# A change to a kernel

A Trainium2 kernel in Tile. Each change is traced through the code before it is run; then its result is given, and at the end why.

## The inputs

From the reference program:

~~~python
D_MODEL = 1024
BATCH = 1
SEQ = 1024
DEPTH = 2
DEC_BATCH = 8
DEC_SEQ = 8
PAST_LEN = 1024
PAGE_SIZE = 128
N_EVEN = (DEPTH + 1) // 2
N_ODD = DEPTH // 2
EPS = 1e-6
A_HEADS = 4
A_DK = 64
A_DV = 128
A_WIDTH = A_HEADS * A_DV
A_QK = A_HEADS * A_DK
A_GATE_RANK = 16
A_GATE_NORM = 16.0
A_CHUNK = 64
B_WIDTH = D_MODEL // 2
B_CONV = 31
EVEN_IN = 2 * A_QK + A_WIDTH + A_GATE_RANK + A_WIDTH + 2 * B_WIDTH
EVEN_OUT = A_WIDTH + B_WIDTH
C_PATTERNS = ((128, 1), (512, 4), (2048, 16))
C_GROUPS = len(C_PATTERNS)
C_HEADS = 4
C_DH = 64
C_QKV = 3 * C_GROUPS * C_HEADS * C_DH
C_WIDTH = C_HEADS * C_DH
C_QBLOCK = 128
D_GROUPS = 4
D_DH = 64
D_WIDTH = D_GROUPS * D_DH
D_CHUNK = 128
ODD_IN = C_QKV + 2 * D_WIDTH
ODD_OUT = C_WIDTH + D_WIDTH
N_BUCKETS = 32
MAX_DIST = 2048
D_FF = 2816
FFN_CONV = 3
kernel_name = "hybrid_gla_conformer_dilated_gmlp_step"
~~~

The reference program's inputs, by name, type and shape:

~~~text
x_prompt: float32 [1, 1024, 1024]
x_sample: float32 [8, 8, 1024]
state_gla: float32 [1, 8, 4, 64, 128]
state_conv_b: float32 [1, 8, 30, 512]
cache_c_w128: float32 [1, 8, 128, 2, 4, 64]
cache_c_w512: float32 [1, 8, 512, 2, 4, 64]
cache_c_w2048: float32 [1, 8, 1024, 2, 4, 64]
state_ffn_conv: float32 [2, 8, 2, 5632]
norm_pre_mix: float32 [2, 1024]
norm_post_mix: float32 [2, 1024]
norm_pre_ffn: float32 [2, 1024]
norm_post_ffn: float32 [2, 1024]
w_in_even: float32 [1, 1024, 2576]
w_gate2: float32 [1, 16, 256]
b_gate: float32 [1, 256]
gla_norm: float32 [1, 128]
conv_b_w: float32 [1, 31, 512]
conv_b_b: float32 [1, 512]
ln_b_g: float32 [1, 512]
ln_b_b: float32 [1, 512]
w_out_even: float32 [1, 1024, 1024]
w_in_odd: float32 [1, 1024, 2816]
rel_bias: float32 [32, 12]
sgu_ln_g: float32 [1, 256]
sgu_ln_b: float32 [1, 256]
sgu_w: float32 [1, 4, 128, 128]
sgu_b: float32 [1, 4, 128]
w_out_odd: float32 [1, 512, 1024]
w_up: float32 [2, 1024, 5632]
ffn_dw_w: float32 [2, 3, 5632]
ffn_dw_b: float32 [2, 5632]
w_down: float32 [2, 2816, 1024]
~~~

## The kernel

This version passes the check below. Parts that the changes do not touch are left out, as marked.

~~~python
import math
from contextlib import ExitStack
import numpy as np
import concourse.bass as bass
import concourse.tile as tile
from concourse import mybir
F32 = mybir.dt.float32
F32R = mybir.dt.float32r
I8 = mybir.dt.int8
AF = mybir.ActivationFunctionType
ALU = mybir.AluOpType
AX = mybir.AxisListType
PSUM = bass.MemoryType.PSUM
DRAM = bass.MemoryType.DRAM
P = 128
D = 1024
KT = D // P
SEQ = 1024
DB = 8
DS = 8
NS = DB * DS
D_FF = 2816
NFF = D_FF // P
EPS = 1e-6
PATTERNS = ((128, 1), (512, 4), (2048, 16))
N_BUCKETS = 32
MAX_DIST = 2048
TABW = 384
NEG = -1.0e30
IN_NAMES = [
# ... lines 31 to 35 left out
OUT_SHAPES = [
# ... lines 37 to 42 left out
def t5_bucket(dist):
    max_exact = N_BUCKETS // 2
    dist = np.asarray(dist)
    d32 = np.maximum(dist, 1).astype(np.float32)
    ratio = np.log(d32 / np.float32(max_exact)).astype(np.float32) / np.float32(math.log(MAX_DIST / max_exact))
    large = max_exact + (ratio * np.float32(N_BUCKETS - max_exact)).astype(np.int32)
    large = np.minimum(large, N_BUCKETS - 1)
    return np.where(dist < max_exact, dist, large)
def shape_constants():
# ... lines 52 to 55 left out
    m = []
    for lv in range(7):
        b = 1 << lv
        up = np.arange(P)[np.arange(P) % (2 * b) >= b][None, :]
        m.append((s // (2 * b) == up // (2 * b)) & (s % (2 * b) < b))
    c["c_lev"] = np.ascontiguousarray(np.stack(m, 1).astype(np.float32))
    c["c_tril"] = np.tril(np.ones((P, P), np.float32))
# ... lines 63 to 80 left out
        ch, hp, b, hd, a = x
# ... lines 82 to 94 left out
    c["c_oh"] = oh
    q = np.arange(32)[:, None] % DS
    k = np.arange(DS)[None, :]
    same, back = q == k, q - 4 == k
    c["c_nm"] = np.ascontiguousarray(np.stack([
        same.astype(np.float32), back.astype(np.float32),
        np.where(same | back, 0.0, NEG).astype(np.float32), np.where(same, 0.0, NEG).astype(np.float32)], 1))
    c["c_neg"] = neg
    return c
VB1, VB2, VQ = ("u", "glr", "q", "k", "v0"), ("v1", "r"), 12
A0 = 0
NV, LW, LQ = 0, 0, 6
HB, CB = 8, False
CH, CL, DH, DL = 16, 16, 0, 0
P1, P2, P3, P4, P5 = (16, 8), (0, 0), (0, 0), (0, 0), (0, 0)
SA, QS, QM, VW = 4, 16, 90, 0.4
PK = 1
SV = 3
LM = {(1, 0): 1, (1, 1): 1, (0, 0): 2}
class Half:
    def __init__(self, idx):
        self.i = idx
        self.t0 = 512 * idx
        self.ns = NS if idx else 0
        self.n = 512 + self.ns
        self.pieces = [(0, 288), (288, 288)] if idx else [(0, 512)]
        self.blocks = [(b * P, P) for b in range(4)] + ([(512, NS)] if idx else [])
class Kern:
    def __init__(self, ctx, tc, I, O):
        self.tc, self.nc, self.I, self.O = tc, tc.nc, I, O
        self.uid = 0
        pool = lambda name, **kw: ctx.enter_context(tc.tile_pool(name=name, **kw))
# ... lines 127 to 129 left out
        self.wp = pool("wp", bufs=3)
        self.ap = pool("ap", bufs=10)
        self.fp = pool("fp", bufs=2)
        self.np_ = pool("np", bufs=1)
        self.mp = pool("mp", bufs=2)
# ... lines 135 to 142 left out
    def nm(self, s):
        self.uid += 1
        return f"{s}_{self.uid}"
    def at(self, h, shape, dt=F32, name="a"):
        return self.ar[h.i].tile(shape, dt, tag="u", name=self.nm(name))
    def mt(self, shape, tag, dt=F32, bufs=None):
        return self.mp.tile(shape, dt, tag=tag, name=self.nm(tag), bufs=bufs)
    def wk(self, i, shape, dt=F32):
        return self.mp.tile(shape, dt, tag=f"w{i}", name=self.nm(f"w{i}"), bufs=1)
    def psm(self):
        return self.pm.tile([P, 512], F32, tag="m", name=self.nm("m"))
    def psn(self):
        return self.psm()
    def dram(self, shape, name):
        return self.dp.tile(shape, F32, tag=self.nm(name), name=self.nm(name))
    def dma(self, out, in_):
        self.nc.sync.dma_start(out, in_)
    def wdma(self, out, in_):
        self.nc.sync.dma_start(out, in_)
    def gdma(self, out, in_):
        self.nc.gpsimd.dma_start(out, in_)
    def tt(self, out, a, b, op):
        self.nc.vector.tensor_tensor(out=out, in0=a, in1=b, op=op)
    def stt(self, out, a, s, b, op0, op1):
        self.nc.vector.scalar_tensor_tensor(out=out, in0=a, scalar=s, in1=b, op0=op0, op1=op1)
    def ts(self, out, a, s1, s2, op0, op1):
        self.nc.vector.tensor_scalar(out=out, in0=a, scalar1=s1, scalar2=s2, op0=op0, op1=op1)
    def gts(self, out, a, s1, s2, op0=ALU.mult, op1=ALU.add):
        self.nc.gpsimd.tensor_scalar(out=out, in0=a, scalar1=s1, scalar2=s2, op0=op0, op1=op1)
    def acopy(self, out, in_, scale=1.0):
        self.nc.scalar.activation(out, in_, AF.Copy, scale=scale)
    def act(self, out, in_, func, **kw):
        self.nc.scalar.activation(out, in_, func, **kw)
    def copy(self, out, in_):
        self.rr += 1
        if self.rr % 2 or self.copy_act:
            self.acopy(out, in_)
        else:
            self.nc.vector.tensor_copy(out, in_)
    def tr(self, out, in_):
        k = in_.shape[0]
        self.nc.tensor.transpose(out, in_, self.ident[:k, :k])
    def mm(self, out, l, r, start, stop):
        self.nc.tensor.matmul(out, l, r, start=start, stop=stop)
    def rstd(self, out, in_, scale):
        p, n = out.shape
        self.ts(out, in_, scale, EPS, ALU.mult, ALU.add)
        self.nc.gpsimd.tensor_tensor(out=out, in0=out, in1=self.mhalf[:p, :n], op=ALU.pow)
    def during(self, gen, weight, products, wait=0):
        self.drain()
        self.bg, self.rate, self.acc, self.cnt, self.want = gen, weight / products, -wait * weight / products, 0.0, weight
    def pump(self, units):
        if self.bg is None:
            return
        self.acc += units * self.rate
        while self.acc > 0:
            w = next(self.bg, None)
            if w is None:
                self.bg = None
                return
            self.acc -= w
            self.cnt += w
    def drain(self):
        if self.bg is not None:
            k = self.cnt
            for w in self.bg:
                self.cnt += w
            self.bg = None
    @staticmethod
    def merge(*gens):
        gens = [[g, w, 0.0] for g, w in gens]
        while gens:
            e = min(gens, key=lambda e: e[2] / e[1])
            w = next(e[0], None)
            if w is None:
                gens.remove(e)
            else:
                e[2] += w
                yield w
    def consts(self):
        nc, I, cp = self.nc, self.I, self.cp
        self.ident = cp.tile([P, P], F32, name="ident")
        self.dma(self.ident, I["c_id"])
        self.ones = cp.tile([P, P], F32, name="ones")
        nc.vector.memset(self.ones, 1.0)
        self.mhalf = cp.tile([P, 8], F32, name="mhalf")
        nc.vector.memset(self.mhalf, -0.5)
    def vec_consts(self):
        nc, I, cp = self.nc, self.I, self.cp
# ... lines 232 to 241 left out
        ps = self.psm()
        self.tr(ps[:, :r0], rows[:r0, :])
        self.vec = cp.tile([P, r0], F32, name="vec")
        nc.vector.tensor_copy(self.vec, ps[:, :r0])
        self.lnh = cp.tile([P, 8], F32, name="lnh")
        c0 = self.col["ln_b_g"]
        self.ts(self.lnh, self.vec[:, c0:c0 + 8], 0.5, 0.0, ALU.mult, ALU.add)
        self.uhalo = cp.tile([P, 4, 30], F32, name="uhalo")
    def mix_consts(self):
        nc, I, cp = self.nc, self.I, self.cp
        self.lev = cp.tile([P, 7, 64], I8, name="lev")
        lf = self.at(self.halves[0], [P, 7, 64], name="lf")
        self.dma(lf, I["c_lev"])
        nc.vector.tensor_copy(self.lev, lf)
        self.bm = cp.tile([NS, DB], F32, name="bm")
        self.dma(self.bm, I["c_bm"])
        sel = cp.tile([P, 64 + P], F32, name="sel")
        self.dma(sel, I["c_sel"])
        self.sel, self.perm = sel[:, :64].rearrange("p (i j x) -> p i j x", i=2, j=2), sel[:, 64:]
        self.rm = cp.tile([P, 4], F32, name="rm")
        self.dma(self.rm, I["c_rm"])
        self.km = cp.tile([P, 4], F32, name="km")
# ... lines 264 to 266 left out
        ps = self.psm()
        for c in range(4):
            self.tr(ps[:, c * 31:(c + 1) * 31], cw[:, c * P:(c + 1) * P])
        self.cvw = cp.tile([P, 4, 31], F32, name="cvw")
        nc.vector.tensor_copy(self.cvw.rearrange("p a b -> p (a b)"), ps[:, :124])
        self.wg2 = cp.tile([32, 256], F32, name="wg2")
        for e in range(2):
            self.dma(self.wg2[16 * e:16 * e + 16, :], I["w_gate2"][0])
        self.dw = []
        for l in range(2):
            dw = cp.tile([P, 4, 2 * NFF], F32, name=f"dw{l}")
            for q in range(2):
# ... lines 279 to 284 left out
                self.tr(ps[:, :88], rw)
                nc.vector.tensor_copy(dw[:, 2 * q:2 * q + 2, :].rearrange("p a b -> p (a b)"), ps[:, :88])
            self.dw.append(dw)
        self.last2 = [cp.tile([P, 2 * NFF, 2], F32, name=f"last2_{l}") for l in range(2)]
        self.lastp = cp.tile([P, 2, 2 * NFF], F32, name="lastp")
        self.lasts = cp.tile([P, DB, 2, 2 * NFF], F32, name="lasts")
        self.fst = cp.tile([P, 2 * NFF, NS // 4], F32, name="fst")
    def v(self, name, k=0):
        c = self.col[name] + k
        return self.vec[:, c:c + 1]
    def chunk(self, w, k0, nk, c0, m):
        raw = self.wp.tile([P, 8, P], F32, tag="raw", name=self.nm("raw"), bufs=2)
        whi = self.wp.tile([P, 8, P], F32R, tag="whi", name=self.nm("whi"))
        wlo = self.wp.tile([P, 8, P], F32R, tag="wlo", name=self.nm("wlo"))
        with self.tc.high_priority(self.ahead):
            self.fill(raw, whi, wlo, w, k0, nk, c0, m)
        return whi, wlo
    def fill(self, raw, whi, wlo, w, k0, nk, c0, m):
        self.wdma(raw[:, :nk, :m], w[k0 * P:(k0 + nk) * P, c0:c0 + m].rearrange("(k p) m -> p k m", p=P))
        self.nw += 1
        if self.nw * self.hi_act % 16 < self.hi_act:
            self.acopy(whi[:, :nk, :m], raw[:, :nk, :m])
        else:
            self.gts(whi[:, :nk, :m], raw[:, :nk, :m], 1.0, 0.0)
        eng = self.nc.gpsimd if self.nw * self.lo_pool % 16 < self.lo_pool else self.nc.vector
        eng.tensor_tensor(out=wlo[:, :nk, :m], in0=raw[:, :nk, :m], in1=whi[:, :nk, :m].bitcast(F32),
                          op=ALU.subtract)
    def gemm(self, h, hs, w, k0, c0, m):
        nk = len(hs)
        whi, wlo = self.chunk(w, k0, nk, c0, m)
        ps = [self.pg.tile([P, 512], F32, tag="g", name=self.nm("g")) for _ in h.pieces]
        for k in range(nk):
            for j, (wt, e) in enumerate(((whi, 0), (whi, 1), (wlo, 0))):
                for q, (p0, pw) in enumerate(h.pieces):
                    self.mm(ps[q][:m, :pw], wt[:, k, :m], hs[k][e][:, p0:p0 + pw],
                            k == 0 and j == 0, k == nk - 1 and j == 2)
            if k % PK == PK - 1 or k == nk - 1:
                self.pump((k % PK + 1) / 8 * h.n / 512)
        return ps
    def gemm_narrow(self, h, hs, w, c0, m):
        raw = self.wp.tile([P, 8, P], F32, tag="raw", name=self.nm("raw"), bufs=2)
        wt = self.wp.tile([P, 8, P], F32R, tag="whi", name=self.nm("whi"))
        with self.tc.high_priority(self.ahead):
            self.fill(raw, wt, wt[:, :, m:], w, 0, KT, c0, m)
        ps = [self.pg.tile([P, 512], F32, tag="g", name=self.nm("g")) for _ in h.pieces]
# ... lines 330 to 336 left out
    def split(self, h, src, tag_pool=None):
        if tag_pool is None:
            hi = self.at(h, [P, h.n], F32R, "hi")
            lo = self.at(h, [P, h.n], F32R, "lo")
        else:
            hi = tag_pool.tile([P, h.n], F32R, tag="act", name=self.nm("hi"))
            lo = tag_pool.tile([P, h.n], F32R, tag="act", name=self.nm("lo"))
        self.acopy(hi, src)
        self.tt(lo, src, hi.bitcast(F32), ALU.subtract)
        return hi, lo
    def sq_add(self, h, ss, src, k):
        if k == 0:
            self.act(ss, src, AF.Square)
            return
        sq = self.np_.tile([P, h.n], F32, tag="sq", name=self.nm("sq"), bufs=1)
        self.act(sq, src, AF.Square)
        self.nc.gpsimd.tensor_tensor(out=ss, in0=ss, in1=sq, op=ALU.add)
    def new_ss(self, h):
        return self.np_.tile([P, h.n], F32, tag="ss", name=self.nm("ss"), bufs=2)
    def rms(self, h, src):
        r = self.np_.tile([P, 8], F32, tag="r", name=self.nm("r"), bufs=2)
        self.rstd(r[:, :4], src[:, :4], 1.0 / D)
        if h.ns:
            self.rstd(r[:NS, 4:5], src[:NS, 4:5], 1.0 / D)
        return r
    def rb(self, h, ss, r=None):
        nb = len(h.blocks)
# ... lines 364 to 368 left out
        rb = self.np_.tile([P, h.n], F32, tag="rb", name=self.nm("rb"), bufs=1)
        for part in ([0, 1, 2, 3], [4]):
# ... lines 371 to 373 left out
            for b in part:
                c0, sz = h.blocks[b]
                dg = self.np_.tile([P, P], F32, tag="dg", name=self.nm("dg"), bufs=2)
# ... lines 377 to 383 left out
    def pre_norm(self, h, xt, ss, name, l, r=None):
        out = []
        for _ in self.pre_steps(h, xt, ss, name, l, out, r):
            pass
        return out
    def pre_steps(self, h, xt, ss, name, l, out, r=None):
        rb = self.rb(h, ss, r)
        yield 1.0
        for k in range(KT):
            self.stt(xt[k], xt[k], self.v(name, l * KT + k), rb, ALU.mult, ALU.mult)
            out.append(self.split(h, xt[k]))
            yield 1.0
# ... lines 396 to 412 left out
    def load_x(self, h, xs, st):
        I = self.I
        xp = I["x_prompt"][0]
        rows = []
        r2 = self.np_.tile([P, 2, 8], F32, tag="r2", name=self.nm("r2"), bufs=1)
# ... lines 418 to 427 left out
        nb = len(h.blocks)
        for i, t in enumerate(rows):
            sz = h.blocks[i % nb][1]
            sq = self.np_.tile([P, 512], F32, tag="sq", name=self.nm("sq"), bufs=1)
            self.act(sq[:sz, :], t, AF.Square, accum_out=r2[:sz, i // nb, i % nb:i % nb + 1])
        yield 1.0
        r1 = self.np_.tile([P, 8], F32, tag="r", name=self.nm("r"), bufs=2)
# ... lines 435 to 452 left out
    def finish(self, h, y, ss, xs):
        yield from self.post_steps(h, y, ss, xs, "norm_post_ffn", 1, None, [])
        yield from self.store_y(h, y)
    def store_y(self, h, y):
        for b, (c0, sz) in enumerate(h.blocks):
# ... lines 458 to 469 left out
    def out_proj(self, h, mo, w, wk0=0):
        hs = [self.split(h, t) for t in mo]
        y = []
        ss = self.new_ss(h)
        for m in range(KT):
            ps = self.gemm(h, hs, w, wk0, m * P, P)
            t = self.at(h, [P, h.n], name="y")
            for q, (p0, pw) in enumerate(h.pieces):
                self.acopy(t[:, p0:p0 + pw], ps[q][:, :pw])
            self.sq_add(h, ss, t, m)
            y.append(t)
        return y, ss
    def ffn_state(self, l):
        src = self.I["state_ffn_conv"][l].rearrange("b r c -> (b r) c")
        for g in range(11):
            nt = 4
            rw = self.wk(1 + g % 2, [16, 512])
            self.dma(rw, src[:, 512 * g:512 * g + 512])
            ps = self.psm()
            for k in range(nt):
                self.tr(ps[:, k * 16:(k + 1) * 16], rw[:, k * P:(k + 1) * P])
            self.nc.vector.tensor_copy(
                self.fst[:, nt * g:nt * g + nt, :].rearrange("p k r -> p (k r)"), ps[:, :nt * 16])
            yield 0.3
    def ffn_up(self, h, hs, l, j):
# ... lines 495 to 497 left out
        for half in range(2):
            jt = j + half * NFF
            ps = self.gemm(h, hs, w, 0, jt * P, P)
            c = self.fp.tile([P, h.n], F32, tag="c", name=self.nm("c"), bufs=3)
            wd = 2 + 512 + (80 if h.ns else 0)
            u = self.fp.tile([P, wd], F32, tag="u", name=self.nm("u"), bufs=2)
# ... lines 504 to 536 left out
        for b, (c0, sz) in enumerate(h.blocks):
# ... lines 538 to 547 left out
    def last_down(self, h, tmp, acts, l, part, y, xt):
# ... lines 549 to 551 left out
        for m in range(KT):
            raw = self.wp.tile([P, 8, P], F32, tag="raw", name=self.nm("raw"), bufs=2)
# ... lines 554 to 556 left out
        def rows(blocks, c1, sq):
# ... lines 558 to 562 left out
            r = self.np_.tile([P, 8], F32, tag="r", name=self.nm("r"), bufs=2)
# ... lines 564 to 582 left out
        for blocks in ([2, 3, 4], [0, 1]):
# ... lines 584 to 586 left out
            for m in range(KT):
                ps = self.pg.tile([P, 512], F32, tag="g", name=self.nm("g"))
# ... lines 589 to 642 left out
    def ffn_rows(self, l):
        dst = self.O["p_ffn_conv"][l, 0].rearrange("r (k p) -> (r k) p", p=P)
        ps = self.psm()
        self.tr(ps[:88, :P], self.lastp.rearrange("p r k -> p (r k)"))
        rw = self.fp.tile([P, P], F32, tag="c", name=self.nm("rw"), bufs=3)
        self.copy(rw[:88, :], ps[:88, :P])
        self.dma(dst, rw[:88, :])
        for b in range(DB):
            ps = self.psm()
            self.tr(ps[:88, :P], self.lasts[:, b].rearrange("p r k -> p (r k)"))
            rw = self.fp.tile([P, P], F32, tag="c", name=self.nm("rw"), bufs=3)
            self.copy(rw[:88, :], ps[:88, :P])
            self.dma(self.O["s_ffn_conv"][l, b].rearrange("r (k p) -> (r k) p", p=P), rw[:88, :])
    def in_even(self, h, hs, st, names):
# ... lines 657 to 663 left out
        for c in range(4 if "u" in names else 0):
# ... lines 665 to 670 left out
            for q, (p0, pw) in enumerate(h.pieces):
                th = self.fp.tile([P, 512], F32, tag="c", name=self.nm("th"), bufs=3)
                self.act(th[:, :pw], pb[q][:, :pw], AF.Tanh, scale=0.5)
                ga = self.fp.tile([P, 512], F32, tag="c", name=self.nm("ga"), bufs=3)
# ... lines 675 to 677 left out
                if w1 < pw:
                    self.stt(usn[:, c, :], th[:, w1:pw], 1.0, ga[:, w1:pw], ALU.add, ALU.mult)
            if not h.i:
                nc.gpsimd.tensor_copy(self.uhalo[:, c, :], u[:, 482:512])
            st["u"].append(u)
        for nme, c0, cnt, m, sc in (("glr", 1024, 1, 16, 1.0), ("q", 0, 2, P, 0.125), ("k", 256, 2, P, 1.0),
                                    ("v0", 512, 2, P, 1.0), ("v1", 768, 2, P, 1.0), ("r", 1040, 4, P, 0.5)):
            if nme not in names:
                continue
            st.setdefault(nme[0], [])
            for c in range(cnt):
                if m < P:
                    ps = self.gemm_narrow(h, hs, w, c0, m)
# ... lines 691 to 699 left out
    def conv_state(self, h, st):
        I, O = self.I, self.O
        src = I["state_conv_b"][0].rearrange("b r c -> (b r) c")
        st["us"] = [self.at(h, [P, DB, 38], name="us") for _ in range(4)]
        for c in range(4):
            self.nc.vector.tensor_copy(st["us"][c][:, :, 30:], st["usn"][:, c, :].rearrange("p (b s) -> p b s", s=8))
        for q in range(2):
            rw = self.wk(1 + q, [P, 512])
            self.dma(rw[:120, :], src[q * 120:(q + 1) * 120, :])
            for c in range(4):
                ps = self.psm()
                self.tr(ps[:, :120], rw[:120, c * P:(c + 1) * P])
                self.copy(st["us"][c][:, 4 * q:4 * q + 4, :30], ps[:, :120].rearrange("p (b r) -> p b r", r=30))
        ps = self.psm()
        for c in range(4):
            self.tr(ps[:30, c * P:(c + 1) * P], st["u"][c][:, 512:542])
        ob = self.wk(1, [P, 512])
        self.copy(ob[:30, :], ps[:30, :])
        self.dma(O["p_conv_b"][0, 0], ob[:30, :])
        ps = self.psm()
        for c in range(4):
            self.tr(ps[:NS, c * P:(c + 1) * P], st["usn"][:, c, :])
        ob = self.wk(2, [P, 512])
        self.copy(ob[:NS, :], ps[:NS, :])
        for b in range(DB):
            self.dma(O["s_conv_b"][0, b, 22:30, :], ob[b * 8:(b + 1) * 8, :])
        self.dma(O["s_conv_b"][0, :, 0:22, :], I["state_conv_b"][0, :, 8:30, :])
    def conv(self, h, st):
        out = []
        for c in range(4):
            u = st["u"][c]
            t = self.at(h, [P, h.n], name="cv")
            tw = lambda k: self.cvw[:, c, k:k + 1]
            bias = self.v("conv_b_b", c)
            if not h.i:
                self.act(t, u, AF.Identity, scale=tw(30), bias=bias)
                for s in range(1, 31):
# ... lines 737 to 749 left out
            out.append(t)
        for b, (c0, sz) in enumerate(h.blocks):
            ps = self.psm()
            for c in range(4):
                self.tr(ps[:sz, c * P:(c + 1) * P], out[c][:, c0:c0 + sz])
            tk = self.wk(1, [P, 512])
            self.layer_norm(tk[:sz, :], ps[:sz, :])
            yield 1.0
# ... lines 758 to 760 left out
            z = tk
            th = self.wk(2, [P, 512])
            for c in range(4):
                self.act(z[:, c * sz:(c + 1) * sz], pb[:, c * sz:(c + 1) * sz], AF.Identity,
# ... lines 765 to 771 left out
    def layer_norm(self, out, src):
        p = src.shape[0]
        s6 = self.mt([P, 6], "s6")
        ag = self.mt([P, 2], "ag")
        r = self.mt([P, 1], "lr")
        self.nc.vector.bn_stats(out=s6[:p, :], in_=src)
        self.nc.vector.bn_aggr(out=ag[:p, :], in_=s6[:p, :])
        self.rstd(r[:p, :], ag[:p, 1:2], 1.0)
        self.ts(out, src, ag[:p, 0:1], r[:p, :], ALU.subtract, ALU.mult)
    def gates(self, h, glr):
        out = []
        for hp in range(2):
            t = self.at(h, [P, h.n], name="ga")
            for q, (p0, pw) in enumerate(h.pieces):
                ps = self.psm()
                self.mm(ps[:, :pw], self.wg2[:, hp * P:(hp + 1) * P], glr[:, p0:p0 + pw], True, True)
                self.act(t[:, p0:p0 + pw], ps[:, :pw], AF.Identity, bias=self.v("b_gate", hp))
            out.append(t)
        tmp = []
        for hp in range(2):
# ... lines 792 to 794 left out
        for hp in range(2):
# ... lines 796 to 800 left out
    def gla(self, h, st):
# ... lines 802 to 807 left out
        for c in range(4):
            t = self.at(h, [P, h.n], name="sr")
            self.dma(t, st["r"][c])
            for p0, pw in h.pieces:
                th = self.wk(3, [P, 512])
                self.act(th[:, :pw], t[:, p0:p0 + pw], AF.Tanh)
                self.stt(t[:, p0:p0 + pw], th[:, :pw], 1.0, t[:, p0:p0 + pw], ALU.add, ALU.mult)
            sr.append(t)
            yield 1.0
        q, k = [], []
        for dst, n in ((q, "q"), (k, "k")):
            for hp in range(2):
                t = self.at(h, [P, h.n], name=n)
                self.dma(t, st[n][hp])
                dst.append(t)
        groups = [h.blocks[:2], h.blocks[2:4]] + ([h.blocks[4:]] if h.ns else [])
        AT = {}
        def pairs(lv):
            for gi, grp in enumerate(groups):
                sz = grp[0][1]
                if sz < P and lv > 2:
                    continue
                nb = len(grp)
                w = sz if lv < 0 else sz // 2
                up = lambda x: x if lv < 0 else x.rearrange("p (n two b) -> p n two b", two=2, b=1 << lv)[:, :, 1, :]
                ps = [self.psm() for _ in range(2)]
                B = 1 << lv if lv > 4 else 0
                low = range(0, P, 2 * B) if B else [0]
                for bi, (c0, _) in enumerate(grp):
                    for hp in range(2):
                        for e in range(2):
                            rs = slice(64 * e, 64 * e + 64)
                            o = (2 * bi + hp) * w
                            if not B:
                                self.mm(ps[e][:sz, o:o + w], k[hp][rs, c0:c0 + sz], up(q[hp][rs, c0:c0 + sz]), True, True)
                            for i, s0 in enumerate(low if B else []):
                                o += i * B
                                self.mm(ps[e][s0:s0 + B, o:o + B], k[hp][rs, c0 + s0:c0 + s0 + B],
                                        q[hp][rs, c0 + s0 + B:c0 + s0 + 2 * B], True, True)
                for e in range(2 if B else 0):
                    for i, s0 in enumerate(low):
                        dst = AT[gi, e][s0:s0 + B, :].rearrange("p (h t) -> p h t", t=P)[:, :2 * nb, s0 + B:s0 + 2 * B]
                        src = ps[e][s0:s0 + B, :2 * nb * w].rearrange("p (h t) -> p h t", t=w)[:, :, i * B:i * B + B]
                        self.copy(dst, src)
                for e in range(0 if B else 2):
                    if lv < 0:
                        AT[gi, e] = self.at(h, [P, 512], name="AT")
                        pv = ps[e][:sz, :2 * nb * w].rearrange("p (h t) -> p h t", t=w)
                        av = AT[gi, e][:sz, :2 * nb * sz].rearrange("p (h t) -> p h t", t=sz)
                        mk = self.ident[:sz, :sz].unsqueeze(1).to_broadcast([sz, 2 * nb, sz])
                        self.tt(av, pv, mk, ALU.mult)
                        continue
                    B, n = 1 << lv, 2 * nb
                    av = AT[gi, e][:sz, :n * sz].rearrange("p (h n two b) -> p h n two b", h=n, two=2, b=B)
                    pv = ps[e][:sz, :n * w].rearrange("p (h n b) -> p h n b", h=n, b=B)
                    mk = self.lev[:sz, lv, :w].rearrange("p (n b) -> p n b", b=B).unsqueeze(1)
                    nc.vector.copy_predicated(av[:, :, :, 1, :], mk.to_broadcast([sz, n, w // B, B]), pv)
                yield 1.0
        def atile(b, hd):
            gi, bi = b // 2, b % 2
            sz = h.blocks[b][1]
            o = (2 * bi + hd // 2) * sz
            return AT[gi, hd % 2][:sz, o:o + sz]
        yield from pairs(-1)
        for hp in range(2):
            self.tt(q[hp], q[hp], a[hp], ALU.mult)
        tot = list(a)
        tb = [self.at(h, [P, h.n], name="tot") for _ in range(2)]
        off = 0
        for lv in range(7):
            B = 1 << lv
            yield from pairs(lv)
            n = h.n if lv < 3 else 512
            nb = n // (2 * B)
            nxt = []
            for hp in range(2):
                qv = q[hp][:, :n].rearrange("p (n two b) -> p n two b", two=2, b=B)
                kv = k[hp][:, :n].rearrange("p (n two b) -> p n two b", two=2, b=B)
                tv = tot[hp][:, :n // B].rearrange("p (n two) -> p n two", two=2)
                self.tt(qv[:, :, 1, :], qv[:, :, 1, :], tv[:, :, 0].unsqueeze(2).to_broadcast([P, nb, B]), ALU.mult)
                self.tt(kv[:, :, 0, :], kv[:, :, 0, :], tv[:, :, 1].unsqueeze(2).to_broadcast([P, nb, B]), ALU.mult)
                nt = tb[hp][:, off:off + nb]
                self.tt(nt, tv[:, :, 0], tv[:, :, 1], ALU.mult)
                nxt.append(nt)
            tot = nxt
            if lv == 2:
                tot3 = nxt
            off += nb
            yield 1.0
        for b, (c0, sz) in enumerate(h.blocks):
            vc = self.wk(4, [P, 4, P])
            for c in range(4):
                self.dma(vc[:, c, :sz], st["v"][c][:, c0:c0 + sz])
            ps = self.psm()
            for c in range(4):
                self.tr(ps[:sz, c * P:(c + 1) * P], vc[:, c, :sz])
            vt = self.wk(5, [P, 512])
            self.copy(vt[:sz, :], ps[:sz, :])
            ps = self.psm()
            for hp in range(2):
                self.tr(ps[:sz, hp * P:(hp + 1) * P], k[hp][:, c0:c0 + sz])
            kt = self.mt([P, 256], "kt", bufs=1)
            self.copy(kt[:sz, :], ps[:sz, :256])
            yield 1.0
            po = [self.psm() for _ in range(2)]
            if sz == P:
                S = self.S
                for hd in range(4):
                    r0, hp = 64 * (hd % 2), hd // 2
                    o = po[hd % 2][:, hp * P:(hp + 1) * P]
                    self.mm(o, atile(b, hd), vt[:, hd * P:(hd + 1) * P], True, S is None)
                    if S is not None:
                        self.mm(o, q[hp][r0:r0 + 64, c0:c0 + sz], S[r0:r0 + 64, hp, :], False, True)
                pk = self.psm()
                for hd in range(4):
                    r0, hp = 64 * (hd % 2), hd // 2
                    self.mm(pk[r0:r0 + 64, hp * P:(hp + 1) * P], kt[:, hd * 64:(hd + 1) * 64],
                            vt[:, hd * P:(hd + 1) * P], True, True)
                Sn = self.mt([P, 2, P], "S")
                for hp in range(2):
                    if S is None:
                        nc.vector.tensor_copy(Sn[:, hp, :], pk[:, hp * P:(hp + 1) * P])
                    else:
                        self.stt(Sn[:, hp, :], S[:, hp, :], tot[hp][:, b:b + 1], pk[:, hp * P:(hp + 1) * P],
                                 ALU.mult, ALU.add)
                self.S = Sn
            else:
                self.gla_sample(h, po, lambda hd: atile(b, hd), vt, kt, q, tot3, c0)
            yield 1.0
            ss = self.mt([P, 4], "oss")
            on = self.wk(3, [P, 512])
            sq = on
            for hd in range(4):
# ... lines 941 to 943 left out
            for e in range(2):
                self.tt(on[:sz, :].rearrange("p (h e t) -> p e h t", h=2, e=2)[:, e],
                        po[e][:sz, :256].rearrange("p (h t) -> p h t", h=2),
                        ss[:sz, e:4:2].unsqueeze(2).to_broadcast([sz, 2, P]), ALU.mult)
            yield 1.0
            pt = self.psm()
# ... lines 950 to 959 left out
    def gla_sample(self, h, po, atile, vt, kt, q, tot3, c0):
        nc, I, O = self.nc, self.I, self.O
        S0 = {}
        for hp in range(2):
# ... lines 964 to 968 left out
        for hd in range(4):
            r0, hp = 64 * (hd % 2), hd // 2
            t = self.at(h, [P, DB * NS], name="qm")
            nc.gpsimd.memset(t, 0.0)
            for b in range(DB):
                nc.vector.tensor_copy(t[r0:r0 + 64, b * NS + b * DS:b * NS + (b + 1) * DS],
                                      q[hp][r0:r0 + 64, c0 + b * DS:c0 + (b + 1) * DS])
            qm.append(t)
        for hd in range(4):
            r0, hp = 64 * (hd % 2), hd // 2
            o = po[hd % 2][:NS, hp * P:(hp + 1) * P]
            self.mm(o, atile(hd), vt[:NS, hd * P:(hd + 1) * P], True, False)
            for b in range(DB):
                self.mm(o, qm[hd][:, b * NS:(b + 1) * NS], S0[hp, b // 4][:, b % 4, :],
                        False, b == DB - 1)
        for hp in range(2):
            for bg in range(2):
                km = self.at(h, [NS, 4, P], name="km")
                self.tt(km, kt[:NS, hp * P:(hp + 1) * P].unsqueeze(1).to_broadcast([NS, 4, P]),
                        self.bm[:, 4 * bg:4 * bg + 4].unsqueeze(2).to_broadcast([NS, 4, P]), ALU.mult)
                pk = self.psm()
                for b in range(4):
                    for e in range(2):
                        hd = 2 * hp + e
                        self.mm(pk[64 * e:64 * e + 64, b * P:(b + 1) * P], km[:, b, 64 * e:64 * e + 64],
                                vt[:NS, hd * P:(hd + 1) * P], True, True)
                s = S0[hp, bg]
                self.tt(s, s, tot3[hp][:, 64 + 4 * bg:64 + 4 * bg + 4].unsqueeze(2).to_broadcast([P, 4, P]), ALU.mult)
                self.tt(s, s, pk.rearrange("p (b v) -> p b v", b=4), ALU.add)
                self.dma(O["s_gla"][0, 4 * bg:4 * bg + 4, 2 * hp:2 * hp + 2].rearrange("b h k v -> (h k) b v"), s)
    def odd_consts(self):
        I = self.I
        rel = self.wk(4, [N_BUCKETS, 12])
        self.dma(rel, I["rel_bias"])
        self.tab = self.dram([12, TABW], "tab")
        self.skew = self.dram([12, P, TABW], "skew")
        for g in range(3):
            oh = self.wk(1, [N_BUCKETS, TABW])
            neg = self.wk(2, [4, TABW])
            tb = self.wk(3, [4, TABW])
            self.dma(oh, I["c_oh"][:, g, :])
            self.dma(neg, I["c_neg"][:, g, :])
            ps = self.psm()
            self.mm(ps[:4, :TABW], rel[:, 4 * g:4 * g + 4], oh, True, True)
            self.tt(tb, ps[:4, :TABW], neg, ALU.add)
            self.dma(self.tab[4 * g:4 * g + 4, :], tb)
# ... lines 1015 to 1021 left out
        nc, I = self.nc, self.I
# ... lines 1023 to 1051 left out
    def sgu_load(self, h, new):
        I = self.I
# ... lines 1054 to 1070 left out
    def in_odd(self, h, hs, background=None):
        O = self.O
# ... lines 1073 to 1079 left out
        def pointwise():
            for nme, c0 in (("du", 2304), ("dv", 2560)):
                st[nme] = []
                for e in range(2):
                    ps = self.gemm(h, hs, w, 0, c0 + e * P, P)
                    t = self.at(h, [P, h.n], name=nme)
                    for q, (p0, pw) in enumerate(h.pieces):
                        self.act(t[:, p0:p0 + pw], ps[q][:, :pw], AF.Gelu_apprx_tanh)
                    st[nme].append(t)
        first = [(g, 0) for g in (1, 2)] if h.ns else []
        order = first + [gk for gk in [(g, kind) for g in range(3) for kind in range(3)] if gk not in first]
        for g, kind in order:
            if h.ns and kind == 0 and g:
                qrow[g] = self.fp.tile([NS, 256], F32, tag="u", name=self.nm("qrow"), bufs=2)
            if h.ns and kind == 1:
                srow[g] = self.fp.tile([NS, 2, 256], F32, tag="u", name=self.nm("srow"), bufs=2)
            for hp in range(2):
# ... lines 1097 to 1133 left out
                if tb:
# ... lines 1135 to 1137 left out
                    rows = self.fp.tile([P, 4, P], F32, tag="c", name=self.nm("rows"), bufs=3)
# ... lines 1139 to 1166 left out
        for b, (c0, sz) in enumerate(h.blocks):
# ... lines 1168 to 1206 left out
    def attention(self, h, st, prev):
# ... lines 1208 to 1215 left out
        for hp in range(2):
# ... lines 1217 to 1229 left out
            S = {}
# ... lines 1231 to 1337 left out
    def add_max(self, out, a, b, mx):
        self.nc.vector.tensor_tensor_reduce(out=out, in0=a, in1=b, scale=1.0, scalar=-3.0e38, op0=ALU.add,
                                            op1=ALU.max, accum_out=mx)
# ... lines 1341 to 1348 left out
        ps = self.psm()
# ... lines 1350 to 1374 left out
        nc, I = self.nc, self.I
# ... lines 1376 to 1381 left out
        def put(i, col, w, row0, x0):
            src = bass.AP(tensor=tab.tensor, offset=tab.offset + row0 * TABW + x0, ap=[[TABW, 4], [1, w]])
            dst = m[0][i:32:8, col:col + w] if col < 512 else me[i:32:8, col - 512:col - 512 + w]
            self.dma(dst, src)
# ... lines 1386 to 1418 left out
    def cache_load(self, h, st, b, e, z, new):
        I = self.I
# ... lines 1421 to 1443 left out
    def parts(self, h, src):
        p = src.shape[0]
        out = [self.at(h, [p, 2, P], F32R, "part") for _ in range(src.shape[1] // P)]
        for g, t in enumerate(out):
            v = src[:, g * P:(g + 1) * P].rearrange("p (x a c) -> p x c a", a=2, c=4)
            hi, lo = [t[:, e].rearrange("p (x c a) -> p x c a", a=2, c=4) for e in range(2)]
            self.acopy(hi, v)
            self.tt(lo, v, hi.bitcast(F32), ALU.subtract)
        return out
    def loader(self, h, st, todo, new, ahead):
        done, held = {}, [0]
        def take(*key):
            while todo and (key not in done or held[0] < ahead):
                k = todo.pop(0)
                done[k] = self.cache_load(h, st, *k, new)
                held[0] += 1 + len(done[k][1])
            t, qt = done.pop(key)
            held[0] -= 1 + len(qt)
            return t, qt
        return take
    def sample_scores(self, h, st):
        nc = self.nc
        new = lambda: self.ap.tile([P, 2, 256], F32, tag="act", name=self.nm("kc"))
# ... lines 1467 to 1484 left out
    def sample_attention(self, h, st):
# ... lines 1486 to 1518 left out
        for stk in range(2):
# ... lines 1520 to 1542 left out
            S = self.at(h, [P, 576], name="S")
# ... lines 1544 to 1558 left out
            PT = self.parts(h, pt[:, :P])
# ... lines 1560 to 1568 left out
            PN = self.parts(h, pt[:NS, :3 * P])
# ... lines 1570 to 1617 left out
    def cache_rows(self):
        I, O = self.I, self.O
        for b in range(DB):
            pin = lambda x: self.tc.keep_in_program_order(x)
            pin(self.nc.sync.dma_start(O["s_kv128"][0, b, :120], I["cache_c_w128"][0, b, 8:]))
            yield 1.0
            pin(self.nc.sync.dma_start(O["s_kv512"][0, b, :504], I["cache_c_w512"][0, b, 8:]))
            yield 1.0
            for q in range(4):
                rs = slice(256 * q, 256 * q + 256)
                pin(self.nc.sync.dma_start(O["s_kv2048"][0, b, rs], I["cache_c_w2048"][0, b, rs]))
                yield 1.0
    def run(self):
        I, O = self.I, self.O
        A, B = self.halves
# ... lines 1633 to 1635 left out
        def norms(h, y, ss, s, post, l, pre, lp, out):
            box = []
            yield from self.post_steps(h, y, ss, xs[s, h.i], post, l, xs[s + 1, h.i], box)
            yield from self.pre_steps(h, y, box[0], pre, lp, out)
        mix_norms = lambda h, y, ss, s, l, out: norms(h, y, ss, s, "norm_post_mix", l, "norm_pre_ffn", l, out)
        QA, QB, QC, QD, QE, QF = 8, 12, 7, 8, 6, 8
# ... lines 1642 to 1646 left out
        for _ in range(NV):
            next(load)
        for _ in vec:
            pass
        for _ in load:
# ... lines 1652 to 1671 left out
        def mix0():
            yield from self.merge((self.conv(B, st[1]), 120), (self.gla(B, st[1]), 48), (self.cache_rows(), 48),
                                  (self.ffn_state(0), 3))
# ... lines 1675 to 1679 left out
        for _ in norms(A, y, ss, 1, "norm_post_ffn", 0, "norm_pre_mix", 1, hA):
# ... lines 1681 to 1683 left out
        def prepare():
            yield from self.odd_consts()
            yield from self.sgu_prepare()
# ... lines 1687 to 1689 left out
        def mix1(h):
            if not h.i:
                yield from self.sample_masks(h)
                yield from self.gmlp(h, so[h.i])
            if h.ns:
                yield from self.sample_attention(h, so[1])
            yield from self.attention(h, so[h.i], so[0])
            oc = so[h.i]["oc"]
            if h.ns:
                for hp in range(2):
                    self.nc.vector.tensor_copy(oc[hp][:, 512:], so[1]["ocs"][:, hp, :])
            so[h.i]["mo"] = oc + so[h.i]["du"]
        nxt = {}
        def close_a():
            self.drain()
            self.hi_act, self.lo_pool = P4
            y, ss = self.out_proj(A, so[0]["mo"], I["w_out_odd"][0])
            nxt["hA"] = []
            self.during(mix_norms(A, y, ss, 2, 1, nxt["hA"]), 18, QC)
# ... lines 1709 to 1714 left out
        def odd_b():
            self.drain()
            act = lambda shape: self.ap.tile(shape, F32, tag="act", name=self.nm("sg"))
            self.copy_act, self.hi_act, self.lo_pool = True, HB, 0
            so[1] = self.in_odd(B, hB, lambda st: self.during(self.merge((self.gmlp(B, st, act), 11), (self.sample_scores(B, st), 48)), 59, QS))
            self.drain()
            self.ffn_rows(0)
            self.copy_act, self.hi_act = CB, 0
            self.during(mix1(B), QM, 45)
        def close_b():
            self.drain()
            self.copy_act = False
            self.hi_act, self.lo_pool = CH, CL
            y, ss = self.out_proj(B, so[1]["mo"], I["w_out_odd"][0])
            nxt["hB"] = []
            self.during(self.merge((mix_norms(B, y, ss, 2, 1, nxt["hB"]), 18), (self.ffn_state(1), 3.3)), 21.3, QE)
# ... lines 1731 to 1734 left out
        def end_a():
            yield from self.finish(A, y, ss, xs[3, 0])
            yield from self.x_rows(B, A, xs[3, 1], rows)
        self.during(end_a(), 19, QF)
        def last(acts, part, y):
            self.ffn_rows(1)
            self.last_down(B, A, acts, 1, part, y, rows)
        self.ffn(B, nxt["hB"], 1, last=last)
def build(tc, I, O):
    with ExitStack() as ctx:
        Kern(ctx, tc, I, O).run()
def kernel(**inputs):
# ... lines 1747 to 1749 left out
    arrays, I, O = {}, {}, {}
    consts = shape_constants()
    for name in IN_NAMES + sorted(consts):
        a = np.ascontiguousarray(consts[name] if name in consts else inputs[name])
        arrays[f"in_{name}"] = a
        I[name] = nc.dram_tensor(f"in_{name}", a.shape, mybir.dt.from_np(a.dtype), kind="ExternalInput").ap()
    for name, shape in OUT_SHAPES:
        O[name] = nc.dram_tensor(f"out_{name}", shape, F32, kind="ExternalOutput").ap()
# ... lines 1758 to 1762 left out
~~~

## The check

Each version is built for the chip and then run in the instruction-level simulator with its race detector on. The run must end, and the outputs must be finite and agree with the reference within bounds. A version can fail by a data race, a semaphore race, a deadlock, NaN or inf, wrong values, a read of memory that it has not written, or a refusal by the build. The simulator fills memory that was never written with NaN and refuses most reads of bytes that still belong to an earlier tile. Tile gives a tile its slot at its first write; tiles of one tag take their slots in the order in which the code first writes them, while other ready work may be reordered; a deadlock over slots is found when the kernel is built. The race detector takes semaphore waits and drains, with what follows from them, as order. Queue order serves between TensorE's matmuls and transposes, except in the row-tile case below; on another engine it does not order a compute instruction's write after an earlier compute instruction's read, whatever the distance. It also counts as data races, when nothing orders them, two engines on one PSUM bank and 32-partition quadrant, reads included; two matmuls from different row tiles of one tiling mode into one bank and quadrant; and two Pool instructions in which different Q7 cores both read or both write the same 16 partitions, the cores being counted from each operand's start partition. A wait on an engine's compute instruction covers its earlier compute instructions. Most reads of SBUF or PSUM bytes last written under another tensor's name are refused, padding included.

## Change 1, to the kernel above

~~~diff
--- before.py
+++ after.py
@@ -107,7 +107,7 @@
 HB, CB = 8, False
 CH, CL, DH, DL = 16, 16, 0, 0
 P1, P2, P3, P4, P5 = (16, 8), (0, 0), (0, 0), (0, 0), (0, 0)
-SA, QS, QM, VW = 4, 16, 90, 0.4
+SA, QS, QM, VW = 4, 14, 90, 0.4
 PK = 1
 SV = 3
 LM = {(1, 0): 1, (1, 1): 1, (0, 0): 2}
@@ -198,6 +198,7 @@
         while self.acc > 0:
             w = next(self.bg, None)
             if w is None:
+                print("done early", self.cnt, self.want)
                 self.bg = None
                 return
             self.acc -= w
@@ -207,6 +208,7 @@
             k = self.cnt
             for w in self.bg:
                 self.cnt += w
+            print("drained", k, self.cnt, self.want)
             self.bg = None
     @staticmethod
     def merge(*gens):
@@ -822,46 +824,63 @@
                 dst.append(t)
         groups = [h.blocks[:2], h.blocks[2:4]] + ([h.blocks[4:]] if h.ns else [])
         AT = {}
+        q2 = [self.wk(4 + hp, [P, 2, 256]) for hp in range(2)]
+        for t in q2:
+            for e in range(2):
+                nc.gpsimd.memset(t[64 * (1 - e):64 * (1 - e) + 64, e, :], 0.0)
         def pairs(lv):
+            B = 1 << max(lv, 0)
+            if 0 <= lv < 5:
+                for hp in range(2):
+                    for e in range(2):
+                        rs = slice(64 * e, 64 * e + 64)
+                        src = q[hp][rs, :512].rearrange("p (n two b) -> p n two b", two=2, b=B)[:, :, 1, :]
+                        nc.gpsimd.tensor_copy(q2[hp][rs, e].rearrange("p (n b) -> p n b", b=B), src)
             for gi, grp in enumerate(groups):
                 sz = grp[0][1]
                 if sz < P and lv > 2:
                     continue
                 nb = len(grp)
                 w = sz if lv < 0 else sz // 2
-                up = lambda x: x if lv < 0 else x.rearrange("p (n two b) -> p n two b", two=2, b=1 << lv)[:, :, 1, :]
+                blocks = [(bi, c0, hp, 2 * bi + hp) for bi, (c0, _) in enumerate(grp) for hp in range(2)]
+                if 0 <= lv < 5:
+                    ps = [self.psm()] * 2 if sz == P else [self.psm() for _ in range(2)]
+                    for bi, c0, hp, o in blocks:
+                        o *= 2 * w
+                        if sz == P:
+                            self.mm(ps[0][:, o:o + 2 * w], k[hp][:, c0:c0 + sz], q2[hp][:, :, c0 // 2:c0 // 2 + w], True, True)
+                        for e in range(0 if sz == P else 2):
+                            rs = slice(64 * e, 64 * e + 64)
+                            up = q[hp][rs, c0:c0 + sz].rearrange("p (n two b) -> p n two b", two=2, b=B)[:, :, 1, :]
+                            self.mm(ps[e][:sz, o + e * w:o + (e + 1) * w], k[hp][rs, c0:c0 + sz], up, True, True)
+                    for e in range(2):
+                        n = 2 * nb
+                        av = AT[gi, e][:sz, :n * sz].rearrange("p (h n two b) -> p h n two b", h=n, two=2, b=B)
+                        pv = ps[e][:sz, :2 * n * w].rearrange("p (h e n b) -> p e h n b", h=n, e=2, b=B)[:, e]
+                        mk = self.lev[:sz, lv, :w].rearrange("p (n b) -> p n b", b=B).unsqueeze(1)
+                        nc.vector.copy_predicated(av[:, :, :, 1, :], mk.to_broadcast([sz, n, w // B, B]), pv)
+                    yield 1.0
+                    continue
                 ps = [self.psm() for _ in range(2)]
-                B = 1 << lv if lv > 4 else 0
-                low = range(0, P, 2 * B) if B else [0]
-                for bi, (c0, _) in enumerate(grp):
-                    for hp in range(2):
-                        for e in range(2):
-                            rs = slice(64 * e, 64 * e + 64)
-                            o = (2 * bi + hp) * w
-                            if not B:
-                                self.mm(ps[e][:sz, o:o + w], k[hp][rs, c0:c0 + sz], up(q[hp][rs, c0:c0 + sz]), True, True)
-                            for i, s0 in enumerate(low if B else []):
-                                o += i * B
-                                self.mm(ps[e][s0:s0 + B, o:o + B], k[hp][rs, c0 + s0:c0 + s0 + B],
-                                        q[hp][rs, c0 + s0 + B:c0 + s0 + 2 * B], True, True)
-                for e in range(2 if B else 0):
-                    for i, s0 in enumerate(low):
-                        dst = AT[gi, e][s0:s0 + B, :].rearrange("p (h t) -> p h t", t=P)[:, :2 * nb, s0 + B:s0 + 2 * B]
-                        src = ps[e][s0:s0 + B, :2 * nb * w].rearrange("p (h t) -> p h t", t=w)[:, :, i * B:i * B + B]
-                        self.copy(dst, src)
-                for e in range(0 if B else 2):
+                for bi, c0, hp, o in blocks:
+                    for e in range(2):
+                        rs = slice(64 * e, 64 * e + 64)
+                        if lv < 0:
+                            self.mm(ps[e][:sz, o * w:(o + 1) * w], k[hp][rs, c0:c0 + sz], q[hp][rs, c0:c0 + sz], True, True)
+                        for i, s0 in enumerate(range(0, P, 2 * B) if lv > 0 else []):
+                            self.mm(ps[e][s0:s0 + B, o * w + i * B:o * w + i * B + B], k[hp][rs, c0 + s0:c0 + s0 + B],
+                                    q[hp][rs, c0 + s0 + B:c0 + s0 + 2 * B], True, True)
+                for e in range(2):
                     if lv < 0:
                         AT[gi, e] = self.at(h, [P, 512], name="AT")
                         pv = ps[e][:sz, :2 * nb * w].rearrange("p (h t) -> p h t", t=w)
                         av = AT[gi, e][:sz, :2 * nb * sz].rearrange("p (h t) -> p h t", t=sz)
                         mk = self.ident[:sz, :sz].unsqueeze(1).to_broadcast([sz, 2 * nb, sz])
                         self.tt(av, pv, mk, ALU.mult)
-                        continue
-                    B, n = 1 << lv, 2 * nb
-                    av = AT[gi, e][:sz, :n * sz].rearrange("p (h n two b) -> p h n two b", h=n, two=2, b=B)
-                    pv = ps[e][:sz, :n * w].rearrange("p (h n b) -> p h n b", h=n, b=B)
-                    mk = self.lev[:sz, lv, :w].rearrange("p (n b) -> p n b", b=B).unsqueeze(1)
-                    nc.vector.copy_predicated(av[:, :, :, 1, :], mk.to_broadcast([sz, n, w // B, B]), pv)
+                    for i, s0 in enumerate(range(0, P, 2 * B) if lv > 0 else []):
+                        dst = AT[gi, e][s0:s0 + B, :].rearrange("p (h t) -> p h t", t=P)[:, :2 * nb, s0 + B:s0 + 2 * B]
+                        src = ps[e][s0:s0 + B, :2 * nb * w].rearrange("p (h t) -> p h t", t=w)[:, :, i * B:i * B + B]
+                        self.copy(dst, src)
                 yield 1.0
         def atile(b, hd):
             gi, bi = b // 2, b % 2
~~~

### Trace

1. The hunks, in order.
   - `QS` goes from 16 to 14. It is used only as the product count of `during` in `odd_b`.
   - `pump` gains a `print` and `drain` gains a `print`.
   - In `gla`, two tiles `q2` are taken from `wk(4)` and `wk(5)` (tags `w4`, `w5`, `bufs=1`), each [P, 2, 256] fp32. Half of each is zeroed on Pool.
   - `pairs` for levels 0 to 4: Pool copies of the upper q halves into `q2`, one PSUM tile for both heads when `sz == P`, and two tiles when `sz` is 64. The predicated copies get a new PSUM view.
   - `pairs` for level -1 and levels 5 and 6: the loops are rewritten over `blocks`.

2. The prints read `self.cnt` and `self.want`. `during` assigns both in the tuple together with `self.bg`, so they exist whenever `bg` is not None. They emit no instruction.

3. `QS`: does a faster rate pull the background past its inputs? The rate goes from 59/16 to 59/14 per unit. A product in half B pumps 8 times 1/8 times 576/512 = 1.125 units. In `in_odd`, 18 q/k/v products exist (9 pairs times 2), and `first` holds 4 of them. If the callback comes after `first`, 14 products remain, giving 15.75 units. The background then ends after about 12.4 products instead of about 14.2. The callback's place and the keys that `sample_scores` reads are left out, so this cannot be closed line by line. The printed order puts q of groups 1 and 2 first, and the shift is under two products. A small risk remains.

4. Space for `q2`: 2*256*4 = 2048 bytes per partition. `vc` is [P, 4, P] = 2048 bytes and `vt` is [P, 512] = 2048 bytes under the same tags, so neither slot grows.

5. Slots `w4` and `w5`: can `q2` block another tile? `q2` is first written by the memsets before `pairs(-1)` and last read by the level 4 matmuls. `vc = self.wk(4, ...)` and `vt = self.wk(5, ...)` are written only in the later loop over `h.blocks`. The printed generators merged with `gla` are `conv` (`wk(1)`, `wk(2)`), `ffn_state` (`wk(1 + g % 2)`) and `cache_rows` (none). `odd_consts` uses `wk(4)`, but belongs to the later `prepare`. Within `gla`, nothing that the level 4 reads need waits for `vc`. Parts of `conv` and `run` are left out, and no cycle shows in the printed lines.

6. Zeroing: `t[64 * (1 - e):64 * (1 - e) + 64, e, :]`. For e=0, partitions 64 to 127 of plane 0 are zeroed; for e=1, partitions 0 to 63 of plane 1. The copies write `q2[hp][rs, e]`: partitions 0 to 63 of plane 0 and 64 to 127 of plane 1. Together all 128 partitions of both planes are written before the first level 0 read. The zero parts are never overwritten.

7. Copy indices. At B=1, `q[:, :512]` becomes n=256, two=2, b=1, and plane 1 gives 256 elements. At B=16, n=16 and b=16 give 256 again. Block c0 starts at group c0/(2B), at packed column c0/2. The slice `c0 // 2:c0 // 2 + w` with w=64 gives 0:64, 64:128, 128:192 and 192:256. That is right for every block.

8. Is q of the right level copied? `yield from pairs(lv)` runs before the level's q and k multiplications, and the copy is inside `pairs`. The previous level's Vector writes precede it in program order, so Tile adds the RAW wait. The copy for the next level overwrites `q2` after this level's matmuls, a WAR between Pool and TensorE that Tile also tracks.

9. Matmul for `sz == P`: contraction over 128 rows, stationary k [128, 128], moving [128, 2, 64], output [128, 128]. Plane e sums only the rows of head e, since the others meet zero. Offsets `o *= 2 * w` give 0, 128, 256, 384, ending at 512 fp32, exactly one bank. The removed matmul also paired a flat output with a three-dimensional moving view of equal element count, and the counts here are 128 and 128. Could 0 times k give NaN? k is loaded in full by `self.dma(t, st[n][hp])` and only multiplied by gate products, so it is finite on the printed path.

10. PSUM rules. The Trainium skill's PSUM page says that `first_mm` clears bits and not data over the bank. Each output region has a single matmul with start and stop, so no partial sum can be lost. At levels 0 to 4 with `sz == P` all matmuls use the full row height, so no different row tiles share the bank. With `sz` = 64 heads e=0 and e=1 are different row tiles, but go to `ps[0]` and `ps[1]`, two banks. Vector reads after the matmuls under Tile's dependency; both reads are on Vector.

11. Read view: `"p (h e n b) -> p e h n b"` over `2 * n * w` columns. For P: n=4, w=64, 512 columns; index h=2*bi+hp has stride 128 and e has stride 64, matching the writes. For 64: n=2, w=32, 128 columns; writes are at o = 0 and 64 plus e*32. `[:, e]` reads only the columns written in `ps[e]`, so no unwritten PSUM is read. The mask is unchanged, and the operand keeps a partition and three free dimensions.

12. Half B, last block: `sz < P and lv > 2` skips it. Levels 0 to 2 read `q[hp][rs, c0:c0 + sz]` directly with c0=512, outside the packed 512 columns, as intended.

13. Level -1: B=1 and `lv > 0` is false, so the inner lists are empty. The matmul writes `o * w:(o + 1) * w` and the AT tile is filled. Level 5: B=32, s0=0 and 64, offsets o*64 and o*64+32; the removed running sum gave the same. Level 6: one entry, B=64. Copies follow in the same order.

14. Pool cores: the new instructions start at partitions 0 and 64. If cores are counted from the operand start, partitions 64 to 79 belong to core 0 here but to core 4 in a 128-partition Pool instruction such as `gts`. Do the same bytes meet both? The `q2` halves are written only by equal starts, level after level. The neighbours in the slots are DMA and the `self.copy` engines, neither on Pool. No printed Pool instruction reads q otherwise. So no byte is shared by differently counted cores. If the detector judged by partition alone, unordered weight-fill instructions beside these copies would matter; whether the builder then adds waits is not shown. On the chip, core k owns partitions 16k onward, by the skill's GPSIMD page.

15. Legality: Pool touches only SBUF here (`q`, `q2`), so the rule against PSUM holds. Input and output of each Pool copy start on the same partition, with 64 partitions each.

16. Weighing: the arithmetic, indices and tile lifetimes agree. The riskiest new access is the Pool write of `q2[hp][rs, e]` at start partition 64 beside full-width Pool work, closed at byte level by the fixed `rs` per plane. Next comes the earlier background under `QS`. The forecast is a pass, with a data race as the likeliest alternative.

Verdict before the run: it passes the check (chance of passing: 76 in 100).

### Result

The version passed the check.

## Why change 1 passed

A near version deadlocked:

~~~text
DeadlockException: Deadlock detected!
Tile w4_1287_6556 (needed by I-6557, InstDMACopy from kernel.py::159) is waiting for a slot of tag 'w4' of pool 'mp' (bufs=1); all of that tag's slots are held by w4_1231_6256.
Tile AT_956_4491 (needed by I-4492, InstTensorTensor from kernel.py::165) is waiting for a slot of tag 'u' of pool 'arB' (bufs=24); all of that tag's slots are held by AT_907_4269, AT_908_4271, AT_925_4373, AT_926_4375, AT_955_4489, cv_831_3864, ga_839_3923, ga_842_3930, k_901_4249, k_902_4251, q2_903_4253, q2_904_4254, q_899_4245, q_900_4247, sr_849_3973, sr_866_4071, sr_877_4115, sr_894_4213, u_470_1799, u_494_2033, u_530_2276, us_810_3795, us_811_3796, us_812_3797.
[cut]
~~~

From that version to this one:

~~~diff
--- before.py
+++ after.py
@@ -825,5 +825,5 @@
         groups = [h.blocks[:2], h.blocks[2:4]] + ([h.blocks[4:]] if h.ns else [])
         AT = {}
-        q2 = [self.at(h, [P, 2, h.n // 2], name="q2") for _ in range(2)]
+        q2 = [self.wk(4 + hp, [P, 2, 256]) for hp in range(2)]
         for t in q2:
             for e in range(2):
@@ -832,10 +832,9 @@
             B = 1 << max(lv, 0)
             if 0 <= lv < 5:
-                n = h.n if lv < 3 else 512
                 for hp in range(2):
                     for e in range(2):
                         rs = slice(64 * e, 64 * e + 64)
-                        src = q[hp][rs, :n].rearrange("p (n two b) -> p n two b", two=2, b=B)[:, :, 1, :]
-                        nc.gpsimd.tensor_copy(q2[hp][rs, e, :n // 2].rearrange("p (n b) -> p n b", b=B), src)
+                        src = q[hp][rs, :512].rearrange("p (n two b) -> p n two b", two=2, b=B)[:, :, 1, :]
+                        nc.gpsimd.tensor_copy(q2[hp][rs, e].rearrange("p (n b) -> p n b", b=B), src)
             for gi, grp in enumerate(groups):
                 sz = grp[0][1]
@@ -846,12 +845,17 @@
                 blocks = [(bi, c0, hp, 2 * bi + hp) for bi, (c0, _) in enumerate(grp) for hp in range(2)]
                 if 0 <= lv < 5:
-                    ps = self.psm()
+                    ps = [self.psm()] * 2 if sz == P else [self.psm() for _ in range(2)]
                     for bi, c0, hp, o in blocks:
-                        self.mm(ps[:sz, 2 * o * w:2 * (o + 1) * w], k[hp][:, c0:c0 + sz],
-                                q2[hp][:, :, c0 // 2:c0 // 2 + w], True, True)
+                        o *= 2 * w
+                        if sz == P:
+                            self.mm(ps[0][:, o:o + 2 * w], k[hp][:, c0:c0 + sz], q2[hp][:, :, c0 // 2:c0 // 2 + w], True, True)
+                        for e in range(0 if sz == P else 2):
+                            rs = slice(64 * e, 64 * e + 64)
+                            up = q[hp][rs, c0:c0 + sz].rearrange("p (n two b) -> p n two b", two=2, b=B)[:, :, 1, :]
+                            self.mm(ps[e][:sz, o + e * w:o + (e + 1) * w], k[hp][rs, c0:c0 + sz], up, True, True)
                     for e in range(2):
                         n = 2 * nb
                         av = AT[gi, e][:sz, :n * sz].rearrange("p (h n two b) -> p h n two b", h=n, two=2, b=B)
-                        pv = ps[:sz, :2 * n * w].rearrange("p (h e n b) -> p e h n b", h=n, e=2, b=B)[:, e]
+                        pv = ps[e][:sz, :2 * n * w].rearrange("p (h e n b) -> p e h n b", h=n, e=2, b=B)[:, e]
                         mk = self.lev[:sz, lv, :w].rearrange("p (n b) -> p n b", b=B).unsqueeze(1)
                         nc.vector.copy_predicated(av[:, :, :, 1, :], mk.to_broadcast([sz, n, w // B, B]), pv)
~~~

The easiest thing to break was slot supply. The near version took the two `q2` tiles with `self.at`, from tag `u` of pool `arB`, `bufs=24`. Its message lists all 24 holders, `q2_903_4253` and `q2_904_4254` among them, while `AT_956_4491`, the sixth `AT` tile listed or waiting, finds no slot. Five `AT` tiles, the `q` and `k` pairs, four `sr`, two `ga`, and seven tiles of `conv` (three `us`, three `u`, one `cv`) hold the rest. `w4_1287_6556` waiting behind `w4_1231_6256` is likely a `vc` tile further down the same stall.

This version writes `self.wk(4 + hp, [P, 2, 256])`. Slots `w4` and `w5` are otherwise first needed in `gla` by `vc` and `vt`, after every level, so the last `q2` reads at level 4 wait for neither. That leaves the arena two slots more. The width shrank too: `h.n // 2` is 288 in half B, 2304 bytes for the two planes, against 2048 for `vc`, so at 256 columns the slots do not grow. With 256 columns the 64-row block has no packed copy, so it reads `q[hp][rs, c0:c0 + sz]` directly. Its two heads are then different row tiles, and `[self.psm() for _ in range(2)]` gives them separate banks. The deciding rule, that a first write needs a free slot of its tag, comes from the message. The deadlock was found by the build; nothing reached a chip.

The trace in hindsight. The forecast was right. Step 5 decided it, with step 4's 2048 bytes; it never weighed tag `u`, where the near version failed. Steps 7, 10 and 11 recount correctly, as do step 3's 1.125, 15.75, 12.4 and 14.2. Step 14 closes with "no byte is shared by differently counted cores", and step 16 repeats it; the stated rule asks about the same 16 partitions, not bytes. A start-64 copy's core 0 and a start-0 fill's core 4 both read partitions 64 to 79, so that pair needs order. Step 14's last sentence, which gives core k the partitions from 16k onward on the chip, is false for these copies: the cores are counted from the operand's start partition there too. The pass settles for this build that it was not flagged. Steps 3 and 5 rested partly on left-out lines of `in_odd`, `conv` and `run`; the pass settles the `QS` doubt in the simulator only.

To carry over. When a rewrite adds long-lived scratch tiles to generators that interleave, count the holders of the chosen tag at the next first write, and compare with a tag whose other users come only after the scratch is dead. Judge Pool operands with start 64 beside start 0 also by the 16 partitions that both read or both write, not only by shared bytes.
